# A change to a kernel

A Trainium2 kernel in Tile. Each change is traced through the code before it is run; then its result is given, and at the end why.

## The inputs

From the reference program:

~~~python
D_MODEL = 1024
BATCH = 1
SEQ = 4096
DEPTH = 1
MIX_WIDTH = D_MODEL
A_WIDTH = MIX_WIDTH // 2
A_HEADS = 4
A_HEAD_DIM = A_WIDTH // A_HEADS
CHUNK = 128
CONV_K = 5
B_WIDTH = MIX_WIDTH - A_WIDTH
B_HEAD_DIM = 64
B_Q_HEADS = B_WIDTH // B_HEAD_DIM
B_KV_HEADS = 2
Q_PER_KV = B_Q_HEADS // B_KV_HEADS
WINDOW = 128
BLOCK = 128
N_BUCKETS = 32
MAX_DISTANCE = 128
EPS = 1e-6
NEG_INF = -1e30
IN_COLS = (2 * A_WIDTH + A_WIDTH + A_WIDTH + A_WIDTH + 4 * A_HEADS
           + B_WIDTH + 2 * B_KV_HEADS * B_HEAD_DIM + B_WIDTH)
kernel_name = 'hybrid_mlstm_swa_parallel_heads'
_drawn_inputs = setup_inputs
def setup_inputs(seed: int = 0) -> dict:
    key = jax.random.key(seed)
    ks = jax.random.split(key, 12)
    f32 = jnp.float32
    x = jax.random.normal(ks[0], (BATCH, SEQ, D_MODEL), f32)
    norm_w = 1.0 + 0.02 * jax.random.normal(ks[1], (DEPTH, D_MODEL), f32)
    w_in = jax.random.normal(ks[2], (DEPTH, D_MODEL, IN_COLS), f32) * (D_MODEL ** -0.5)
    conv_w = jax.random.normal(ks[3], (DEPTH, CONV_K, 2 * A_WIDTH), f32) * (CONV_K ** -0.5)
    conv_b = 0.02 * jax.random.normal(ks[4], (DEPTH, 2 * A_WIDTH), f32)
    ig_b = 0.1 * jax.random.normal(ks[5], (DEPTH, 2 * A_HEADS), f32)
    fg_b = (jnp.tile(jnp.linspace(3.0, 6.0, A_HEADS, dtype=f32), 2)[None, :]
            + 0.1 * jax.random.normal(ks[6], (DEPTH, 2 * A_HEADS), f32))
    gate_b = jnp.concatenate([ig_b, fg_b], axis=-1)
    mhn_w = 1.0 + 0.02 * jax.random.normal(ks[7], (DEPTH, A_WIDTH), f32)
    sink = 0.5 * jax.random.normal(ks[8], (DEPTH, B_Q_HEADS), f32)
    rel_bias = 0.5 * jax.random.normal(ks[9], (N_BUCKETS, B_Q_HEADS), f32)
    w_out = jax.random.normal(ks[10], (DEPTH, MIX_WIDTH, D_MODEL), f32) * (MIX_WIDTH ** -0.5)
    final_norm_w = 1.0 + 0.02 * jax.random.normal(ks[11], (D_MODEL,), f32)
    return {'x': x, 'norm_w': norm_w, 'w_in': w_in, 'conv_w': conv_w, 'conv_b': conv_b,
            'gate_b': gate_b, 'mhn_w': mhn_w, 'sink': sink, 'rel_bias': rel_bias,
            'w_out': w_out, 'final_norm_w': final_norm_w}
def setup_inputs(seed=0):
    import zlib
    import numpy as np
    out = dict(_drawn_inputs(seed))
    spreads = {}
    factors = {'norm_w': 3.337,
     'conv_b': 46.183,
     'mhn_w': 23.536,
     'sink': 64.0,
     'rel_bias': 3.081,
     'final_norm_w': 8.004}
    for name, (base, spread) in spreads.items():
        noise = np.random.default_rng([zlib.crc32(name.encode()), seed]).standard_normal(out[name].shape)
        drawn = base * np.exp(spread * noise) if base else spread * noise
        out[name] = jnp.asarray(drawn.astype(out[name].dtype))
    for name, factor in factors.items():
        out[name] = (out[name] * factor).astype(out[name].dtype)
    return out
~~~

## The kernel

This version passes the check below. Parts that the changes do not touch are left out, as marked.

~~~python
import math
from contextlib import ExitStack
import numpy as np
import concourse.bass as bass
import concourse.tile as tile
from concourse import mybir
from concourse.masks import make_identity
F32 = mybir.dt.float32
F32R = mybir.dt.float32r
BF16 = mybir.dt.bfloat16
AF = mybir.ActivationFunctionType
ALU = mybir.AluOpType
PSUM = bass.MemoryType.PSUM
DRAM = bass.MemoryType.DRAM
S = 4096
D = 1024
KT = 8
NH = 4
NCH = 32
# ... lines 20 to 23 left out
def f32(ap):
    return ap.bitcast(F32)
class Ctx:
    pass
def setup(nc, tc, A, es):
    c = Ctx()
    c.nc, c.tc, c.A, c.es = nc, tc, A, es
    c.cp = es.enter_context(tc.tile_pool(name="const", bufs=1))
    c.wp = es.enter_context(tc.tile_pool(name="wgt", bufs=12))
    c.xp = es.enter_context(tc.tile_pool(name="xbuf", bufs=14))
    dp = es.enter_context(tc.tile_pool(name="dram", bufs=1, space=DRAM))
    pp = []
    nb = {"pj": 3, "a": 2, "b": 2, "c": 1}
    c.ps = lambda tag, shape, name: pp[-1].tile(shape, F32, tag=tag, bufs=c.nb[tag], name=name)
    c.nb = nb
    c.psum_es = None
    def psum(nb):
        if c.psum_es is not None:
            c.psum_es.close()
        c.psum_es = ExitStack()
        c.nb = nb
# ... lines 45 to 51 stand in the diff
    c.w_d = dp.tile([2, NCH, NH, 128], F32, name="w_d")
    c.q_d = dp.tile([NCH, 128, 512], F32, name="q_d")
    c.k_d = dp.tile([NCH, 128, 512], F32, name="k_d")
    c.kf_d = dp.tile([NCH, 128, 516], F32, name="kf_d")
    c.v_d = dp.tile([NCH, 128, 516], F32, name="v_d")
    c.cb_d = dp.tile([NCH, 128, 516], F32, name="cb_d")
    c.rs_d = dp.tile([16, 256], F32, name="rs_d")
# ... lines 59 to 66 stand in the diff
    c.nhalf = c.cp.tile([128, 4], F32, name="nhalf")
    nc.gpsimd.memset(c.nhalf, -0.5)
# ... lines 69 to 73 left out
def xtile(c, shape, dt, name):
    return c.xp.tile(shape, dt, tag="x4", name=name)
# ... lines 76 to 78 left out
    st = xtile(c, [128, nk, ncol], F32, name)
    c.nc.sync.dma_start(st, src)
    return st
def load_split(c, dst_h, dst_l, src, k0, nk, ncol, name, scales=None, st=None):
    nc = c.nc
    st = stage(c, src, nk, ncol, name) if st is None else st
# ... lines 85 to 91 left out
def behind(c, ins):
    return c.tc.issue_after(ins.ins) if ins is not None else ExitStack()
def cost(w, f):
    f.cost = w
    return f
# ... lines 97 to 109 left out
    for at, p in sorted(pieces, key=lambda z: z[0]):
# ... lines 111 to 117 left out
    wh, wl, xh, xl = ops
    nc.tensor.matmul(out, wl, xh, start=first, stop=False)
    nc.tensor.matmul(out, wh, xl, start=False, stop=False)
    nc.tensor.matmul(out, wh, xh, start=False, stop=last)
# ... lines 122 to 124 left out
def pass1(c):
    nc, tc, A = c.nc, c.tc, c.A
    NB = 16
    with ExitStack() as es:
        wk = es.enter_context(tc.tile_pool(name="p1", bufs=1, reuse_waits="tile"))
        x_in, LAST = {}, {}
# ... lines 131 to 149 left out
        def norm_both(b):
            norm_sq(b)
            ss, xs = SS.pop(b)
            with tc.high_priority(offset=EV):
                rstd = wk.tile([128, 2], F32, tag="rstd", bufs=2, name=f"rstd{b}")
                nc.vector.tensor_scalar(rstd, ss, 1.0 / D, EPS, ALU.mult, ALU.add)
                ins = nc.gpsimd.tensor_tensor(out=rstd, in0=rstd, in1=c.nhalf[:, 0:2], op=ALU.pow)
# ... lines 157 to 173 left out
        RAW, RSB = {}, {}
# ... lines 175 to 182 left out
        def load_raw(b, h):
            if b >= NB:
                return
            t = xtile(c, [128, 4, 256], F32, f"xraw{b}_{h}")
            LAST["raw"] = nc.sync.dma_start(t, A["xt"][b, :, 4 * h:4 * h + 4, :])
            RAW.setdefault(b, []).append(t)
        def norm_rows(b, after=None):
# ... lines 190 to 200 left out
        def spread(b):
# ... lines 202 to 204 left out
            with behind(c, LAST.get("at")):
                LAST["rsb"] = nc.sync.dma_start(RSB[b], c.rs_d[b].partition_broadcast(128))
        def scale_raw(b):
            with behind(c, LAST.get("pool")):
# ... lines 209 to 214 stand in the diff
                x = RAW[b][kk // 2][:, 2 * (kk % 2):2 * (kk % 2) + 2, :]
                xt = xtile(c, [128, 2, 2, 258], F32R, f"xT{b}_{kk}")
# ... lines 217 to 233 stand in the diff
        rbx = ohb[0:33, 1040:1168]
        nc.gpsimd.memset(rb[32:33, :], 1.0)
        nc.scalar.dma_start(oh, A["onehot"])
        nc.scalar.dma_start(rb[0:32, :], A["rel_bias"])
# ... lines 238 to 288 left out
        KK, Q, V, XT, ST = {}, {}, {}, {}, {}
# ... lines 290 to 301 left out
                st = wk.tile([128, 4], F32, tag="st", bufs=4, name=f"st{sl}")
# ... lines 303 to 329 left out
        PT, AB, OP = {}, {}, {}
# ... lines 331 to 355 left out
                AB[n] = wk.tile([128, 4, 128], F32, tag="ab", bufs=1, name=f"ab{n}")
# ... lines 357 to 379 left out
            def unit(kk):
                tp = c.ps("pj", [128, 2, 256], f"xtp{b}_{kk}")
                for k in range(2):
                    for i in range(2):
                        nc.tensor.transpose(tp[:, k, i * 128:(i + 1) * 128],
                                            xs[i][:, (2 * kk + k) * 128:(2 * kk + k + 1) * 128], c.ident)
                xt = xtile(c, [128, 2, 2, 258], F32R, f"xT{b}_{kk}")
                with tc.high_priority(offset=EV):
                    LAST["cast"] = nc.scalar.copy(xt[:, :, 0, 2:], tp)
                    nc.vector.tensor_tensor(out=xt[:, :, 1, 2:], in0=tp, in1=f32(xt[:, :, 0, 2:]), op=ALU.subtract)
                put(b, kk, xt)
# ... lines 391 to 394 left out
        def kproj(b):
            R = {}
# ... lines 397 to 421 left out
        def vproj(b):
            R = {}
# ... lines 424 to 427 left out
                    R[i] = c.ps("pj", [128, 2, 144], f"vp{n}")
# ... lines 429 to 451 left out
        def qproj(b):
            R = {}
            Q[b] = []
            def unit(m, k, j):
                if k == 0 and j == 0:
                    R["x"] = views(b)
                    R[m] = c.ps("pj", [128, 256], f"qp{b}_{m}")
                (xh, xl), qp = R["x"], R[m]
                w, x = ((1, xh), (0, xl), (0, xh))[j]
                nc.tensor.matmul(qp, wq[k // 2][:, k % 2, w, m * 128:m * 128 + 128], x[k],
                                 start=(k == 0 and j == 0), stop=(k == KT - 1 and j == 2))
                if k < KT - 1 or j < 2:
                    return
                qv = qp.rearrange("p (c q) -> p c q", c=4)
                qt = wk.tile([128, 4, 2, 64], F32R, tag="q", bufs=6, name=f"q{b}_{m}")
                with tc.high_priority(offset=EV):
                    for z in range(2):
                        a = slice(z * 64, z * 64 + 64)
                        o = slice(64 - z * 64, 128 - z * 64)
                        LAST["q"] = nc.scalar.activation(qt[a, :, z, :], qv[a], AF.Copy, scale=0.125)
                    for z in range(2):
                        a = slice(z * 64, z * 64 + 64)
                        o = slice(64 - z * 64, 128 - z * 64)
                        nc.vector.scalar_tensor_tensor(qt[o, :, z, :], qv[a], 0.125, f32(qt[a, :, z, :]),
                                                       ALU.mult, ALU.subtract)
                Q[b].append(qt)
# ... lines 478 to 497 left out
            def unit(n, k, j):
                if k == 0 and j == 0:
                    R[n] = c.ps("pj", [128, 512], f"v2p{n}")
                    if n % 2:
                        T[n // 2] = xtile(c, [128, 2, NH, 129], F32, f"v2t{n}")
                        nc.gpsimd.memset(T[n // 2][:, :, :, 128:129], 1.0)
                h, l = xview7(c, n, k)
                a, m = ((l, 0), (h, 1), (h, 0))[j]
                nc.tensor.matmul(R[n], a, c.w2[0][k // 2][:, k % 2, m, :], start=(k == 0 and j == 0),
                                 stop=(k == KT - 1 and j == 2))
                if k < KT - 1 or j < 2:
                    return
                t = c.v2[n] = T[n // 2][:, n % 2]
                nc.scalar.copy(t[:, :, 0:128], R[n].rearrange("p (h d) -> p h d", h=NH))
                nc.sync.dma_start(c.v_d[n], t.rearrange("p h d -> p (h d)"))
# ... lines 513 to 553 left out
        for b in range(NB - 3):
            if b:
                spread(b + 3)
            with behind(c, rsb3 if b == 1 else None):
                load_rows(b + 4)
            s1 = slot(4 * b + 1)
            A1 = slot(4 * b) + [lambda: norm_rows(b + 4, LAST["act"])]
            A1 += s1[:5] + [lambda: scale_raw(b + 3)] + s1[5:]
# ... lines 562 to 568 stand in the diff
        c.x7 = XT
        pieces = []
        for sl in range(4 * (NB - 3), 4 * NB):
            pieces += slot(sl)
        pieces += [(lambda i=i: att_o(2 * NCH - 1, i)) for i in range(3)]
        hooks = [(2 + 6 * i, lambda i=i: w2_piece(i)) for i in range(16)]
        hooks += [(p, lambda i=i: gate1(c, wk, i)) for i, p in enumerate((52, 54, 55, 57, 58, 60, 64))]
        hooks.sort(key=lambda h: h[0])
        hooks += [(100, lambda: gate2(c, wk)), (113, lambda: gate3(c, wk))]
        for p, f in hooks[::-1]:
            pieces.insert(p, f)
# ... lines 580 to 585 stand in the diff
    c.nc.vector.scalar_tensor_tensor(w[:, k % 2, 1, :], st, s, f32(w[:, k % 2, 0, :]), ALU.mult, ALU.subtract)
def xview7(c, n, k):
    t = c.x7[n // 2][k // 2]
    cs = slice(2 + (n % 2) * 128, 130 + (n % 2) * 128)
# ... lines 590 to 596 left out
        for t, nm in ((cw, "conv_w"), (cb, "conv_b")):
# ... lines 598 to 604 left out
        nc.scalar.activation(e, e, AF.Exp, scale=-1.0)
# ... lines 606 to 642 left out
    for out, src in ((cm[:, 0], a[:, 0]), (backwards(cm[:, 1]), backwards(a[:, 1]))):
        nc.vector.tensor_tensor_scan(out, src, src, -3.0e38, ALU.max, ALU.max)
    cl = c.cp.tile([128, 16], F32, name="cl")
    for i, src in enumerate((b[:, 0, 127:128], b[:, 1, 0:1], cm[:, 0, 127:128], cm[:, 1, 0:1])):
# ... lines 647 to 688 left out
    dp = c.ps("b", [128, 256], "dp")
# ... lines 690 to 723 left out
def load_xt(c, b, off, name, k):
    nc = c.nc
    t0 = b * 512
    lo = max(t0 - off, 0)
    z = lo - (t0 - off)
# ... lines 729 to 735 stand in the diff
    return bass.AP(tensor=t.tensor, offset=t.offset + n + 2 * g * NCH,
                   ap=[t.ap[0], [NCH, 2], [128 + NCH - 1 - 2 * n, 2]])
def pass2(c):
    nc, tc, A = c.nc, c.tc, c.A
    with ExitStack() as es:
        wk = es.enter_context(tc.tile_pool(name="p2", bufs=1, reuse_waits="tile"))
# ... lines 742 to 745 left out
        for j in range(4):
            wqs.append(wk.tile([128, 2, 512], F32, tag="kt", bufs=4, name=f"w2s2{j}"))
# ... lines 748 to 753 left out
        wk.tile([128, NH, 129], F32, tag="v", bufs=4, name="v2_")
        wk.tile([128, 2, 4, 128], F32R, tag="kt", bufs=4, name="kt_")
        C0 = wk.tile([128, NH, 129], F32, tag="C", bufs=2, name="C_init")
        nc.gpsimd.memset(C0, 0.0)
        CB, HL, XB = {NCH - 1: C0}, {}, {}
        VS, KTS, WV, KF, US = dict(c.v2), {}, {}, {}, {}
        def xv(b, k, lo, hi):
            if b < 7:
                return XB[b][k][:, 0, lo:hi], XB[b][k][:, 1, lo:hi]
# ... lines 763 to 795 stand in the diff
                if k == 0 and j == 0:
                    US["v", n] = c.ps("pj", [128, 512], f"v2p{n}")
                vp = US["v", n]
                h, l = xv(b, k, 2 + i * 128, 130 + i * 128)
                a, m = ((l, 0), (h, 1), (h, 0))[j]
                nc.tensor.matmul(vp, a, wv[k // 2][:, k % 2, m, :], start=(k == 0 and j == 0),
                                 stop=(k == KT - 1 and j == 2))
                if k < KT - 1 or j < 2:
                    return
                vt = wk.tile([128, NH, 129], F32, tag="v", bufs=4, name=f"v2_{n}")
                nc.gpsimd.memset(vt[:, :, 128:129], 1.0)
                nc.scalar.copy(vt[:, :, 0:128], vp.rearrange("p (h d) -> p h d", h=NH))
                nc.sync.dma_start(c.v_d[n], vt.rearrange("p h d -> p (h d)"))
                VS[n] = vt
            return [(lambda k=k, j=j: unit(k, j)) for k in range(KT) for j in range(3)]
        def qkproj(b, m):
# ... lines 812 to 815 left out
            R = {}
            def unit(lo, hi, k, j):
# ... lines 818 to 843 left out
                th = wk.tile([128, 512], F32, tag="th", bufs=1, name=f"th{b}_{m}")
                c.qth = nc.scalar.activation(th, acc, AF.Tanh)
                nc.vector.scalar_tensor_tensor(acc, th, 1.0, acc, ALU.add, ALU.mult)
                dst = c.k_d if m >= 4 else c.q_d
                nc.sync.dma_start(dst[4 * b:4 * b + 4, :, h * 128:h * 128 + 128].rearrange("n p t -> p n t"),
                                  acc.rearrange("p (n t) -> p n t", n=4))
                if m >= 4:
                    KTS[b, h] = acc
            return [[[(lambda z=z: unit(*z)) for z in [(lo, hi, k, j) for j in range(3)]] for k in range(KT)]
# ... lines 853 to 864 stand in the diff
            ps = [qkproj(7, m) for m in (1, 2, 3)]
            xb = lambda k: cost(0.0, lambda: XB.setdefault(6, []).append(load_xt(c, 6, 2, "xb", k)))
            out = [u for p in ps for u in flat(p[:-1])]
            out += [xb(k) for k in range(4)]
            for k in range(KT):
# ... lines 870 to 894 left out
        def kvmm(n, hh):
# ... lines 896 to 899 left out
                CB[n - 1] = wk.tile([128, NH, 129], F32, tag="C", bufs=2, name=f"C{n}")
                KF[n] = wk.tile([128, NH, 129], F32, tag="kf", bufs=2, name=f"kf{n}")
            Cn, kf = CB[n - 1], KF[n]
            kv = c.ps("ab"[hh % 2], [128, 2, 129], f"kv{n}_{hh}")
            kt, (wh, wl) = KTS[b, hh], WV[n]
            three_k(nc, kv, (kt[:, 0, i, :], kt[:, 1, i, :], wh[:, hh], wl[:, hh]), True, True)
            c.kfc = nc.scalar.copy(kf[:, hh, :], kv[:, 0, :])
            c.cst = nc.vector.scalar_tensor_tensor(
                Cn[:, hh, :], C[:, hh, :], c.decay[:, 1, hh, NCH - 1 - n:NCH - n], kv[:, 1, :],
                ALU.mult, ALU.add)
# ... lines 910 to 936 stand in the diff
                    gate4(c)
                    rnorm(c)
# ... lines 939 to 945 left out
            fill = flat(qkproj(b, 0))
            if b == 7:
                fill.append(cost(0.0, lambda: (gate5(c), weigh(n3))))
# ... lines 949 to 982 stand in the diff
    xT = c.XZ
    R, nxt = {}, []
    def unit(pr, k, i):
        if k == 0:
            R[i] = c.ps("pj", [128, 512], f"zbp{b}_{2 * pr + i}")
        ps = R[i]
        g = 2 * pr + i
        w = wb[k // 2][:, k % 2, :, g * 128:g * 128 + 128]
        three_k(nc, ps, (w[:, 0, :], w[:, 1, :], xT[k][:, 0, :], xT[k][:, 1, :]), k == 0, k == KT - 1)
        if pr and i and b < 7:
            nxt.append(load_xt(c, b + 1, 0, "xc", k))
            c.XZ = nxt
        if k < KT - 1:
            return
        t, at = tiles(f"{b}_{g}")
        nc.sync.dma_start(at, c.at_d[4 * b:4 * b + 4, :, g * 128:g * 128 + 128].rearrange("n p t -> p n t"))
        tv = t.rearrange("p n t -> p (n t)")
        nc.scalar.activation(tv, ps, AF.Tanh, scale=0.5)
        nc.vector.scalar_tensor_tensor(tv, tv, 1.0, ps, ALU.add, ALU.mult)
        nc.vector.tensor_mul(tv, tv, at.rearrange("p n t -> p (n t)"))
        nc.gpsimd.dma_start(c.y_d[4 * b:4 * b + 4, :, 4 + g, :].rearrange("n p t -> p n t"), t)
    if pairs:
        seq = [(pr, k, i) for pr in range(2) for k in range(KT) for i in range(2)]
    else:
        seq = [(pr, k, i) for pr in range(2) for i in range(2) for k in range(KT)]
    return [(lambda z=z: unit(*z)) for z in seq]
def pass3(c):
# ... lines 1010 to 1038 stand in the diff
            load_split(c, w[:, :, 0, :], w[:, :, 1, :], win_src(c, 2 * j, 2, 2560, 512), 2 * j, 2, 512, f"w3s{j}")
            c.w3.append(w)
        def decays(n):
# ... lines 1042 to 1044 left out
            for d in range(2):
# ... lines 1046 to 1048 left out
                with behind(c, TZ.get("t")):
                    for h in range(NH):
                        nc.scalar.activation(e[:, d, h, :], e[:, d, h, :], AF.Exp, bias=tmone(c, 0, d, h, n),
                                             scale=-1.0)
        def scores(n):
            L = Ls[n]
            e = L["e"]
            sp = c.ps("c", [128, NH, 128], f"S{n}")
            for h in range(NH):
                nc.tensor.matmul(sp[:, h, :], L["k"][:, h, :], L["q"][:, h, :], start=True, stop=True)
# ... lines 1059 to 1065 stand in the diff
        def weigh_q(n):
            if n >= NCH:
                return
# ... lines 1069 to 1075 stand in the diff
            num = NUM[n, h // 2]
            for d in range(2):
                out = num[:, i, d * 129:d * 129 + 129]
                nc.tensor.matmul(out, L["w"][:, d, h, :], C[:, h, d, :], start=True, stop=False)
# ... lines 1080 to 1085 left out
            hs = HS[n]
# ... lines 1087 to 1097 left out
            to, zs = OZ["o", n], OZ["z", n]
# ... lines 1099 to 1105 left out
            for h in range(NH):
                nc.vector.scalar_tensor_tensor(hs[:, h, :], hs[:, h, :], ss[:, h:h + 1], zs[:, h, :],
# ... lines 1108 to 1201 stand in the diff
            while n and stream:
                u = stream.pop(0)
# ... lines 1204 to 1226 stand in the diff
            fill = take(42)
# ... lines 1228 to 1246 stand in the diff
            interleave(fill, pieces)
    tail(c)
def out_prep(c, wk, t):
    nc, A = c.nc, c.A
    st = [xtile(c, [128, D], F32, f"wos{t}_{i}") for i in range(2)]
# ... lines 1252 to 1254 left out
        nc.scalar.activation(st[i], st[i], AF.Copy, scale=c.ws[:, t:t + 1] if i == 0 else 0.5)
# ... lines 1256 to 1264 left out
    for i, src in enumerate((b11, t2, b21, t1, t3)):
        out_split(c, wk, i, t, src)
def out_late(c, wk, t):
    st = xtile(c, [128, 2, 512], F32, f"wol{t}")
# ... lines 1269 to 1284 left out
        nc, A = c.nc, c.A
        self.c, self.wk, self.j = c, wk, j
# ... lines 1287 to 1304 left out
        c, wk, j = self.c, self.wk, self.j
# ... lines 1306 to 1317 left out
        nc, wk, j = self.c.nc, self.wk, self.j
# ... lines 1319 to 1331 left out
        src = (lambda: a11, lambda: self.s2, lambda: a12, lambda: self.s1, lambda: self.s[:, 0],
               lambda: self.s[:, 1], lambda: a22)[i]()
# ... lines 1334 to 1340 left out
        split = j == NCH // 2 - 1 and i == 6
        a, w = self.ops[i], c.w4[i]
        for lo, hi in ((0, 256), (256, 512)) if split else ((0, 512),):
            p = self.b[lo] = c.ps("pj", [128, 512], f"o{i}_{j}_{lo}")[:, 0:hi - lo]
# ... lines 1345 to 1352 left out
        nc, wk, j = self.c.nc, self.wk, self.j
# ... lines 1354 to 1357 left out
        def add(x, v):
            self.dve = nc.vector.tensor_add(x, p, v)
# ... lines 1360 to 1401 left out
    nc, tc, A = c.nc, c.tc, c.A
    c.psum({"pj": 8})
    with ExitStack() as es:
        wk = es.enter_context(tc.tile_pool(name="p4", bufs=1, reuse_waits="tile"))
        c.w4 = [[] for _ in range(7)]
        c.act = None
        c.ws = wk.tile([128, 4], F32, name="ws")
# ... lines 1409 to 1451 left out
        LAST = {}
# ... lines 1453 to 1476 left out
        after = OutPair(c, wk, 1)
# ... lines 1478 to 1502 left out
def body(nc, tc, A):
    with ExitStack() as es:
# ... lines 1505 to 1510 stand in the diff
            pass3(c)
            c.psum_es.close()
def host(x, norm_w, w_in, conv_w, conv_b, gate_b, mhn_w, sink, rel_bias, w_out, final_norm_w):
    a = lambda t: np.ascontiguousarray(np.asarray(t))
    w_in = a(w_in)[0]
# ... lines 1516 to 1541 left out
    arrays, A = {}, {}
    for name, a in host(**inputs).items():
        arrays[name] = a
        A[name] = nc.dram_tensor(name, a.shape, mybir.dt.from_np(a.dtype), kind="ExternalInput").ap()
# ... lines 1546 to 1550 left out
~~~

## The check

Each version is built for the chip and then run in the instruction-level simulator with its race detector on. The run must end, and the outputs must be finite and agree with the reference within bounds. A version can fail by a data race, a semaphore race, a deadlock, NaN or inf, wrong values, a read of memory that it has not written, or a refusal by the build. The simulator fills memory that was never written with NaN and refuses most reads of bytes that still belong to an earlier tile. Tile gives a tile its slot at its first write; tiles of one tag take their slots in the order in which the code first writes them, while other ready work may be reordered; a deadlock over slots is found when the kernel is built. The race detector takes semaphore waits and drains, with what follows from them, as order. Queue order serves between TensorE's matmuls and transposes, except in the row-tile case below; on another engine it does not order a compute instruction's write after an earlier compute instruction's read, whatever the distance. It also counts as data races, when nothing orders them, two engines on one PSUM bank and 32-partition quadrant, reads included; two matmuls from different row tiles of one tiling mode into one bank and quadrant; and two Pool instructions in which different Q7 cores both read or both write the same 16 partitions, the cores being counted from each operand's start partition. A wait on an engine's compute instruction covers its earlier compute instructions. Most reads of SBUF or PSUM bytes last written under another tensor's name are refused, padding included.

## Change 1, to the kernel above

~~~diff
--- before.py
+++ after.py
@@ -45,7 +45,7 @@
         pp.append(c.psum_es.enter_context(tc.tile_pool(name=f"psum{len(pp)}", bufs=1, space=PSUM, reuse_waits="tile")))
     c.psum = psum
     psum(nb)
-    c.xT_d = dp.tile([2, KT, 128, S], F32, name="xT_d")
+    c.xT_d = dp.tile([KT // 2, 128, 4, S], F32, name="xT_d")
     c.at_d = dp.tile([NCH, 128, 512], F32, name="at_d")
     c.bv_d = dp.tile([8, 32, 512], F32, name="bv_d")
     c.m_d = dp.tile([2, NCH, NH, 128], F32, name="m_d")
@@ -59,8 +59,9 @@
     c.r_d = dp.tile([NCH, 2, 4, 128], F32, name="r_d")
     c.bt_d = dp.tile([4, 128, 2, 512], F32, name="bt_d")
     c.y_d = dp.tile([NCH, 128, KT, 128], F32, name="y_d")
-    c.xo_d = dp.tile([NCH // 2, 7, 128, 512], F32, name="xo_d")
-    c.wt_d = dp.tile([7, 2, 128, 2, 512], F32, name="wt_d")
+    c.xo_d = dp.tile([NCH // 2, 4, 128, 4, 256], F32, name="xo_d")
+    c.x0_d = dp.tile([2, 2, 128, 4, 256], F32, name="x0_d")
+    c.wt_d = dp.tile([7, 2, 128, 2, 2, 512], F32, name="wt_d")
     c.ident = c.cp.tile([128, 128], F32, name="ident")
     make_identity(nc, c.ident)
     c.nw = c.cp.tile([128, KT], F32, name="nw")
@@ -209,6 +210,8 @@
                 for x in RAW[b]:
                     nc.gpsimd.tensor_tensor(out=x, in0=x, in1=RSB[b].unsqueeze(1).broadcast_to([128, 4, 256]),
                                             op=ALU.mult)
+                for h, x in enumerate(RAW[b]):
+                    nc.gpsimd.dma_start(c.xo_d[b, h], x)
         def splits(b):
             XT[b] = []
             def unit(kk):
@@ -217,17 +220,18 @@
                 nc.scalar.copy(xt[:, :, 0, 2:], x)
                 LAST["pool"] = nc.gpsimd.tensor_tensor(out=xt[:, :, 1, 2:], in0=x, in1=f32(xt[:, :, 0, 2:]), op=ALU.subtract)
                 put(b, kk, xt)
-                if kk % 2:
-                    load_raw(b + 1, kk // 2)
-            return [cost(0.0, lambda kk=kk: unit(kk)) for kk in range(4)]
+            def sums():
+                LAST["pool"] = block_sums(c, RAW[b])
+                for h, x in enumerate(RAW[b]):
+                    nc.gpsimd.dma_start(c.xo_d[b, 2 + h], x)
+                    load_raw(b + 1, h)
+            return [cost(0.0, lambda kk=kk: unit(kk)) for kk in range(4)] + [cost(0.0, sums)]
         def put(b, kk, xt):
             t0 = b * 256
             if b == NB - 2:
                 nc.vector.tensor_copy(xt[:, :, :, 0:2], f32(XT[b - 1][kk][:, :, :, 256:258]))
-            for z in range(2):
-                q = nc.sync if b < 3 else nc.gpsimd
-                q.dma_start(c.xT_d[z, 2 * kk:2 * kk + 2, :, t0:t0 + 256].rearrange("k p t -> p k t"),
-                            f32(xt[:, :, z, 2:]))
+            q = nc.sync if b < 3 else nc.gpsimd
+            q.dma_start(c.xT_d[kk, :, :, t0:t0 + 256], f32(xt[:, :, :, 2:]).rearrange("p k z t -> p (k z) t"))
             XT[b].append(xt)
         ohb = c.wp.tile([128, 1168], F32, tag="w8", name="ohb")
         oh, bsb, rb = ohb[0:33, 0:512], ohb[:, 512:1024], ohb[0:33, 1024:1032]
@@ -562,7 +566,7 @@
             A2 = slot(4 * b + 2) + slot(4 * b + 3)
             interleave(qproj(b + 1), A1)
             f2, tu = kproj(b + 2) + vproj(b + 2), splits(b + 3)
-            for p, u in zip((12, 20, 28, 36)[::-1], tu[::-1]):
+            for p, u in zip((8, 15, 22, 29, 33)[::-1], tu[::-1]):
                 f2.insert(p, u)
             interleave(f2, A2)
         w2_stage(0)
@@ -580,6 +584,13 @@
         fill = qproj(NB - 2) + kproj(NB - 1) + vproj(NB - 1) + qproj(NB - 1) + v2_units(range(31, 27, -1))
         interleave(fill, pieces)
         sinks()
+def block_sums(c, r):
+    nc = c.nc
+    (a, d), (b, e) = [(x[:, :, 0:128], x[:, :, 128:256]) for x in r]
+    nc.gpsimd.tensor_tensor(out=a, in0=a, in1=d, op=ALU.subtract)
+    nc.gpsimd.tensor_tensor(out=d, in0=d, in1=e, op=ALU.add)
+    nc.gpsimd.tensor_tensor(out=e, in0=e, in1=a, op=ALU.subtract)
+    return nc.gpsimd.tensor_tensor(out=b, in0=b, in1=e, op=ALU.subtract)
 def w2_split(c, w, st, k):
     s = c.nw[:, k:k + 1]
     c.nc.scalar.activation(w[:, k % 2, 0, :], st, AF.Copy, scale=s)
@@ -729,7 +740,7 @@
     t = xtile(c, [128, 2, 512 + off], F32R, f"{name}{b}_{k}")
     if z:
         nc.gpsimd.memset(f32(t[:, :, 0:z]), 0.0)
-    nc.sync.dma_start(f32(t[:, :, z:]), c.xT_d[:, k, :, lo:t0 + 512].rearrange("z p t -> p z t"))
+    nc.sync.dma_start(f32(t[:, :, z:]), c.xT_d[k // 2, :, 2 * (k % 2):2 * (k % 2) + 2, lo:t0 + 512])
     return t
 def tmpair(c, kind, n, g):
     t = c.TM[:, kind]
@@ -763,33 +774,67 @@
             i, lo, hi = (14, lo, hi) if hi <= 258 else (15, lo - 256, hi - 256)
             t = c.x7[i][k // 2][:, k % 2]
             return t[:, 0, lo:hi], t[:, 1, lo:hi]
-        def xunit(b, z):
-            i, kk = divmod(z, 4)
-            j = 2 * b + i
-            u = xtile(c, [128, 8, 128], F32, f"u{j}_{kk}")
-            add = lambda o, x, y, op: nc.gpsimd.tensor_tensor(out=o, in0=x, in1=y, op=op)
-            for k, sl in ((kk, slice(0, 8, 7)), (kk + 4, slice(2, 7, 4))):
-                h, l = [f32(v).rearrange("p (e t) -> p e t", e=2) for v in xv(b, k, 2 + 256 * i, 258 + 256 * i)]
-                add(u[:, sl, :], h, l, ALU.add)
-            add(u[:, 3], u[:, 7], u[:, 6], ALU.add)
-            add(u[:, 1], u[:, 3], u[:, 0], ALU.subtract)
-            add(u[:, 4], u[:, 0], u[:, 7], ALU.subtract)
-            add(u[:, 5], u[:, 2], u[:, 1], ALU.subtract)
-            nc.gpsimd.dma_start(c.xo_d[j, :, :, kk * 128:kk * 128 + 128].rearrange("i p t -> p i t"), u[:, 0:7])
+        def xunit(j):
+            r, h = [], {}
+            def load():
+                for i in range(2):
+                    r.append(xtile(c, [128, 4, 256], F32, f"u{j}_{i}"))
+                    for z in range(2):
+                        nc.sync.dma_start(r[i][:, 2 * z:2 * z + 2], c.xT_d[2 * i + z, :, 0:4:2, 256 * j:256 * j + 256])
+            def whole():
+                for i in range(2):
+                    for z in range(2):
+                        nc.gpsimd.dma_start(r[i][:, 2 * z:2 * z + 2], c.xT_d[2 * i + z, :, 1:4:2, 256 * j:256 * j + 256],
+                                            accum_op=ALU.add)
+            def keep(t):
+                for i in range(2):
+                    nc.gpsimd.dma_start(c.xo_d[j, t + i], r[i])
+            def sums():
+                block_sums(c, r)
+                if j:
+                    keep(2)
+            def high(i):
+                h[i] = xtile(c, [128, 4, 256], F32R, f"uh{i}")
+                nc.scalar.copy(h[i], r[i])
+                nc.gpsimd.dma_start(c.x0_d[i, 0], f32(h[i]))
+            def low(i):
+                nc.vector.tensor_tensor(out=r[i].bitcast(F32R), in0=r[i], in1=f32(h[i]), op=ALU.subtract)
+                nc.gpsimd.dma_start(c.x0_d[i, 1], r[i])
+            if j:
+                return [load, whole, lambda: keep(0), sums]
+            return [load, whole, sums] + [f for i in range(2) for f in (lambda i=i: high(i), lambda i=i: low(i))]
         def wunit(z):
             t, g = divmod(z, 4)
-            u = xtile(c, [128, 8, 128], F32, f"wu{t}_{g}")
-            add = lambda o, x, y, op: nc.gpsimd.tensor_tensor(out=o, in0=x, in1=y, op=op)
-            for k, sl in ((t, slice(0, 8, 7)), (t + 4, slice(2, 6, 3))):
-                src = A["w_in"][k * 128:k * 128 + 128, 1536:2560].rearrange("p (e f) -> p e f", e=2)
-                nc.sync.dma_start(u[:, sl, :], src[:, :, g * 128:g * 128 + 128])
-                nc.scalar.activation(u[:, sl, :], u[:, sl, :], AF.Copy, scale=c.nw[:, k:k + 1])
-            add(u[:, 3], u[:, 7], u[:, 0], ALU.subtract)
-            add(u[:, 1], u[:, 5], u[:, 3], ALU.subtract)
-            add(u[:, 4], u[:, 5], u[:, 7], ALU.subtract)
-            add(u[:, 6], u[:, 2], u[:, 1], ALU.subtract)
-            nc.gpsimd.dma_start(c.wt_d[:, t // 2, :, t % 2, g * 128:g * 128 + 128].rearrange("i p f -> p i f"), u[:, 0:7])
-        WU = list(range(16))
+            T = {}
+            def store(x, a):
+                nc.gpsimd.dma_start(c.wt_d[:, t // 2, :, t % 2, a, g * 128:g * 128 + 128].rearrange("i p f -> p i f"), x)
+            def load():
+                u = T["u"] = xtile(c, [128, 8, 128], F32, f"wu{t}_{g}")
+                for k, sl in ((t, slice(0, 8, 7)), (t + 4, slice(4, 6))):
+                    src = A["w_in"][k * 128:k * 128 + 128, 1536:2560].rearrange("p (e f) -> p e f", e=2)
+                    nc.sync.dma_start(u[:, sl, :], src[:, :, g * 128:g * 128 + 128])
+            def sums():
+                u = T["u"]
+                for k, sl in ((t, slice(0, 8, 7)), (t + 4, slice(4, 6))):
+                    nc.scalar.activation(u[:, sl, :], u[:, sl, :], AF.Copy, scale=c.nw[:, k:k + 1])
+                nc.vector.tensor_sub(u[:, 2], u[:, 7], u[:, 0])
+                nc.vector.tensor_sub(u[:, 1], u[:, 5], u[:, 2])
+                nc.vector.tensor_sub(u[:, 3], u[:, 5], u[:, 7])
+                nc.vector.tensor_sub(u[:, 6], u[:, 4], u[:, 1])
+                h = T["h"] = xtile(c, [128, 7, 128], F32R, f"wh{t}_{g}")
+                nc.scalar.copy(h, u[:, 0:7])
+                store(f32(h), 0)
+            def low():
+                u, h = T["u"], T["h"]
+                nc.vector.tensor_tensor(out=u[:, 0:7].bitcast(F32R), in0=u[:, 0:7], in1=f32(h), op=ALU.subtract)
+                store(u[:, 0:7], 1)
+            return [load, sums, low]
+        SIDE = [xunit(2), xunit(1), xunit(0)] + [wunit(z) for z in range(16)]
+        SIDE = [f for u in SIDE for f in u]
+        def side(k=1):
+            for _ in range(k):
+                if SIDE:
+                    SIDE.pop(0)()
         def vproj(n):
             b, i = n // 4, n % 4
             def unit(k, j):
@@ -853,12 +898,20 @@
                     for lo, hi in parts]
         def flat(parts):
             return [u for p in parts for k in p for u in k]
+        def seam(k):
+            op = lambda i: (lambda: c.ops0.setdefault(i, operand0(c, i)))
+            w = lambda i, j: (lambda: opweights(c, i, j))
+            ld = lambda nm: (lambda: load_scan(c, 0, (nm,)))
+            return ([op(1)], [op(2), w(4, 0)], [op(3)], [ld("e"), w(4, 1)], [ld("w")], [ld("cc"), w(5, 0)], [op(4)],
+                    [w(5, 1)])[k]
         def last_two(b):
             p2, p3 = qkproj(b, 2), qkproj(b, 3)
             out = flat(p2[:-1]) + flat(p3[:-1])
             for k in range(KT):
                 out += p2[-1][k] + p3[-1][k]
-                if b:
+                if b == 0:
+                    out += [cost(0.0, f) for f in seam(k)]
+                else:
                     out.append(cost(0.0, lambda k=k: XB.setdefault(b - 1, []).append(load_xt(c, b - 1, 2, "xb", k))))
             return out
         def last_three():
@@ -910,27 +963,25 @@
             if hh == NH - 1:
                 nc.gpsimd.dma_start(c.kf_d[n], kf.rearrange("p h d -> p (h d)"))
         for b in range(7, -1, -1):
-            XU = [lambda z=z, b=b: xunit(b, z) for z in range(8)]
-            def more(w):
-                if XU:
-                    XU.pop(0)()
-                if w and WU and 0 < b < 7:
-                    wunit(WU.pop(0))
             for pair in () if b == 7 else ((3, 2), (1, 0)):
                 vu = [vproj(4 * b + i) for i in pair]
                 for k in range(KT):
                     for u in vu[0][3 * k:3 * k + 3] + vu[1][3 * k:3 * k + 3]:
                         u()
-                more(False)
+                    if b and k % 2:
+                        side()
             if b == 0:
+                assert not SIDE
+                c.ops0 = {0: operand0(c, 0)}
                 for i in range(2):
                     for j in range(2):
                         opweights(c, i, j)
             for m in range(4, 8):
-                for u in flat(qkproj(b, m)):
+                us = flat(qkproj(b, m))
+                for i, u in enumerate(us):
                     u()
-                if b < 7:
-                    more(m % 2)
+                    if 0 < b < 7 and i % 12 == 11 and m < 7:
+                        side()
                 if b == 7 and m in (5, 6):
                     w2q((0, 1) if m == 5 else (2, 3))
                 if b == 7 and m == 6:
@@ -949,34 +1000,44 @@
             fill += last_three() if b == 7 else flat(qkproj(b, 1)) + last_two(b)
             at = [((8, 16, 28, 38)[h] / 96, lambda h=h, b=b: ktp(b, h)) for h in range(NH)]
             if b == 0:
-                def w1(i, j, late):
-                    with behind(c, c.kta if late == 0 else c.kfc), behind(c, c.ktv if late == 0 else c.cst):
-                        opweights(c, i, j)
-                at += [(37 / 96, lambda: [opweights(c, 2, j) for j in range(2)])]
-                at += [((39 + 8 * z) / 96, lambda z=z: w1(3, z, z)) for z in range(2)]
-                at += [((60 + 10 * z) / 96, lambda z=z: w1(4 + z // 2, z % 2, 1)) for z in range(3)]
+                at += [((4 + 8 * z) / 96, lambda z=z: opweights(c, 2 + z // 2, z % 2)) for z in range(4)]
             k0 = 44 if b == 7 else 34
             at += [((k0 + (96 - k0) * (4 * (n3 - n) + hh) / 16) / 96, lambda n=n, hh=hh: kvp(n, hh))
                    for n in range(n3, n3 - 4, -1) for hh in range(NH)]
-            if b == 7:
-                at += [((52 + 4 * z) / 96, lambda: more(False)) for z in range(8)]
-            else:
-                at += [(z / 96, lambda: more(True)) for z in (5, 20)]
             place(fill, at)
-            if b == 0:
-                opweights(c, 5, 1)
-                c.x0 = XB[0]
 def opweights(c, i, j, pool=None):
     nc = c.nc
     if pool is None:
         w = wtile(c, [128, 2, 2, 512], f"wt{i}_{j}")
     else:
         w = pool.tile([128, 2, 2, 512], F32R, tag="wx", bufs=2, name=f"wt{i}_{j}")
-    st = xtile(c, [128, 2, 512], F32, f"ws{i}_{j}")
-    nc.sync.dma_start(st, c.wt_d[i, j])
-    nc.scalar.copy(w[:, :, 0, :], st)
-    nc.vector.tensor_sub(w[:, :, 1, :], st, f32(w[:, :, 0, :]))
+    nc.sync.dma_start(f32(w), c.wt_d[WORD[i], j])
     c.wt[i].append(w)
+WORD = (0, 1, 2, 3, 5, 4, 6)
+OPT = ((0, 0), (3, 1), (2, 1), (2, 0), (3, 0), (1, 0), (1, 1))
+def operand0(c, i):
+    t = xtile(c, [128, 4, 2, 128], F32R, f"op{i}")
+    h, e = OPT[i]
+    for z in range(2):
+        if h < 2:
+            c.nc.sync.dma_start(f32(t[:, 2 * z:2 * z + 2]).rearrange("p k a t -> p (k a) t"),
+                                c.xT_d[2 * h + z, :, :, 128 * e:128 * e + 128])
+        else:
+            c.nc.sync.dma_start(f32(t[:, :, z, :]), c.x0_d[h - 2, z, :, :, 128 * e:128 * e + 128])
+    return t
+def load_scan(c, n, names):
+    r = c.Ls.setdefault(n, {})
+    for nm in names:
+        if n >= NCH:
+            continue
+        if nm == "cc":
+            t = r[nm] = xtile(c, [128, NH, 2, 129], F32, f"CC{n}")
+            c.nc.sync.dma_start(t[:, :, 1, :], c.cb_d[n].rearrange("p (h d) -> p h d", h=NH))
+            continue
+        e = r[nm] = xtile(c, [128, 2, NH, 128], F32, f"{nm.upper()}{n}")
+        for d in range(2):
+            m = (c.m_d if nm == "e" else c.w_d)[d, n if d == 0 else NCH - 1 - n].rearrange("h t -> (h t)")
+            c.nc.sync.dma_start(e[:, d].rearrange("p h t -> p (h t)"), m.partition_broadcast(128))
 def zunits(c, tiles, b, pairs=True):
     nc = c.nc
     wb = c.w3
@@ -1010,29 +1071,23 @@
     nc, tc, A = c.nc, c.tc, c.A
     with ExitStack() as es:
         wk = es.enter_context(tc.tile_pool(name="p3", bufs=1, reuse_waits="tile"))
-        c.psum({"pj": 2, "n": 2, "c": 1, "y": 1})
-        Ls, CCs, OZ, HS, NUM, OPS = {}, {}, {}, {}, {}, {}
+        c.psum({"pj": 3, "n": 2, "c": 1})
+        Ls, OZ, HS, NUM, OPS, RAW = c.Ls, {}, {}, {}, {}, {}
         TZ = {}
         def small(tag, bufs, name):
             return wk.tile([128, NH, 128], F32, tag=tag, bufs=bufs, name=name)
+        BUFS = {"k": 1, "q": 2, "kf": 1, "v": 2}
         def load(n, names):
-            r = Ls.setdefault(n, {})
             for nm in names:
                 if n >= NCH:
                     continue
-                if nm in "ew":
-                    e = r[nm] = xtile(c, [128, 2, NH, 128], F32, f"{nm.upper()}{n}")
-                    for d in range(2):
-                        m = (c.m_d if nm == "e" else c.w_d)[d, n if d == 0 else NCH - 1 - n].rearrange("h t -> (h t)")
-                        nc.sync.dma_start(e[:, d].rearrange("p h t -> p (h t)"), m.partition_broadcast(128))
-                    continue
-                if nm == "cc":
-                    t = CCs[n] = xtile(c, [128, NH, 2, 129], F32, f"CC{n}")
-                    nc.sync.dma_start(t[:, :, 1, :], c.cb_d[n].rearrange("p (h d) -> p h d", h=NH))
+                if nm not in BUFS:
+                    load_scan(c, n, (nm,))
                     continue
                 d = {"q": c.q_d, "k": c.k_d, "kf": c.kf_d, "v": c.v_d}[nm]
                 w = 129 if nm in ("kf", "v") else 128
-                t = r[nm] = wk.tile([128, NH, w], F32, tag="l" + nm, bufs=2 if nm == "v" else 1, name=f"l{nm}{n}")
+                t = wk.tile([128, NH, w], F32, tag="l" + nm, bufs=BUFS[nm], name=f"l{nm}{n}")
+                Ls.setdefault(n, {})[nm] = t
                 TZ[nm, n] = nc.sync.dma_start(t.rearrange("p h d -> p (h d)"), d[n])
         def zweights(j):
             w = wtile(c, [128, 2, 2, 512], f"w3_{j}")
@@ -1059,7 +1114,7 @@
             for d in range(2):
                 c.em = nc.vector.tensor_mul(e[:, d], sp, e[:, d])
         def state(n):
-            CN, CC = CCs[n + 1], CCs[n]
+            CN, CC = Ls[n + 1]["cc"], Ls[n]["cc"]
             for h in range(NH):
                 nc.vector.scalar_tensor_tensor(CN[:, h, 0, :], CC[:, h, 0, :], c.decay[:, 0, h, n:n + 1],
                                                Ls[n]["kf"][:, h, :], ALU.mult, ALU.add)
@@ -1069,7 +1124,7 @@
             w, q = Ls[n]["w"], Ls[n]["q"]
             nc.vector.tensor_tensor(out=w, in0=w, in1=q.unsqueeze(1).broadcast_to([128, 2, NH, 128]), op=ALU.mult)
         def heads(n, h):
-            L, C = Ls[n], CCs[n]
+            L, C = Ls[n], Ls[n]["cc"]
             i = h % 2
             if i == 0:
                 NUM[n, h // 2] = c.ps("n", [128, 2, 512], f"num{n}_{h}")
@@ -1108,94 +1163,106 @@
                                                ALU.mult, ALU.mult)
         def yout(n):
             hs = HS.pop(n)
-            yp = c.ps("y", [128, NH, 128], f"yp{n}")
+            yp = c.ps("c", [128, NH, 128], f"yp{n}")
             for h in range(NH):
                 nc.tensor.transpose(yp[:, h, :], hs[:, h, :], c.ident)
-            ya = small("th", 1, f"ya{n}")
+            ya = small("ya", 1, f"ya{n}")
             nc.scalar.copy(ya, yp)
             nc.gpsimd.dma_start(c.y_d[n][:, 0:4, :], ya)
-        def op_load(g):
-            j, i = divmod(g, 7)
-            if j >= NCH // 2 or (j == 0 and i in (0, 2)):
+        def raw(j, t):
+            if j >= NCH // 2:
                 return
-            t = OPS[g] = small("xr", 2, f"xr{j}_{i}")
-            nc.sync.dma_start(t.rearrange("p k t -> p (k t)"), c.xo_d[j, i])
-        def op_split(g):
-            if g not in OPS:
+            x = RAW[j, t] = xtile(c, [128, 4, 256], F32, f"r{j}_{t}")
+            if t:
+                nc.sync.dma_start(x, c.xo_d[j, t])
+            else:
+                nc.sync.dma_start(x[:, :, 0:128], c.xo_d[j, 0, :, :, 0:128])
+        def split(j, i):
+            if i == 7:
+                j, i = j + 1, 0
+            if j >= NCH // 2:
                 return
-            st = OPS[g]
-            t = OPS[g] = xtile(c, [128, 2, 4, 128], F32R, f"op{g}")
-            nc.scalar.copy(t[:, 0], st)
-            (nc.gpsimd if g % 7 % 2 else nc.vector).tensor_tensor(out=t[:, 1], in0=st, in1=f32(t[:, 0]),
-                                                                   op=ALU.subtract)
-        def operand(g, z, k):
-            if g in (0, 2):
-                return c.x0[k + 2 * g][:, z, 2:130]
-            return OPS[g][:, z, k, :]
+            if j == 0:
+                if i > 4:
+                    c.ops0[i] = operand0(c, i)
+                OPS[0, i] = c.ops0[i]
+                return
+            t, e = OPT[i]
+            x = RAW[j, t][:, :, 128 * e:128 * e + 128]
+            op = OPS[j, i] = xtile(c, [128, 4, 2, 128], F32R, f"op{j}_{i}")
+            nc.scalar.copy(op[:, :, 0, :], x)
+            (nc.gpsimd if i % 2 else nc.vector).tensor_tensor(out=op[:, :, 1, :], in0=x, in1=f32(op[:, :, 0, :]),
+                                                              op=ALU.subtract)
         def pair(j):
-            P, T = {}, {}
+            P = {}
             n = 2 * j
+            f = lambda t: t.rearrange("p h d -> p (h d)")
+            def new(nm, m):
+                t = OZ[nm, m] = small("oz", 6, f"{nm}{m}")
+                return f(t)
+            def silu(m):
+                z = OZ["z", m]
+                th = small("th", 1, f"th{m}")
+                TZ["t"] = nc.scalar.activation(th, z, AF.Tanh, scale=0.5)
+                nc.vector.scalar_tensor_tensor(z, th, 1.0, z, ALU.add, ALU.mult)
             def evict(i):
-                p = P[i]
-                f = lambda t: t.rearrange("p h d -> p (h d)")
-                def silu(m):
-                    z = OZ["z", m]
-                    th = small("th", 1, f"th{m}")
-                    TZ["t"] = nc.scalar.activation(th, z, AF.Tanh, scale=0.5)
-                    nc.vector.scalar_tensor_tensor(z, th, 1.0, z, ALU.add, ALU.mult)
+                p = P.pop(i)
+                get = lambda nm, m: f(OZ[nm, m])
+                add = nc.vector.tensor_add
                 with tc.high_priority(offset=EV):
                     if i == 0:
-                        OZ["z", n] = small("z", 3, f"z{n}")
+                        nc.scalar.copy(new("o", n), p)
                     elif i == 1:
-                        T["u"] = small("u", 1, f"u{j}")
+                        add(new("o", n + 1), p, get("o", n))
+                    elif i == 2:
+                        add(new("z", n), p, get("o", n + 1))
+                    elif i == 3:
+                        add(new("z", n + 1), p, get("z", n))
+                        add(get("o", n + 1), p, get("o", n + 1))
                     elif i == 4:
-                        OZ["z", n + 1] = small("z", 3, f"z{n + 1}")
-                    elif i in (2, 6):
-                        o = OZ["o", n + i // 4] = small("o", 2, f"o{n + i // 4}")
-                    z, u = f(OZ["z", n]), f(T["u"]) if i else None
-                    if i == 0:
-                        nc.scalar.copy(z, p)
-                    elif i == 4:
-                        nc.vector.tensor_add(f(OZ["z", n + 1]), p, z)
-                        nc.vector.tensor_add(u, p, u)
+                        add(get("z", n), p, get("z", n))
                     else:
-                        dst, src = {1: (u, z), 2: (f(o) if i == 2 else 0, z), 3: (z, u), 5: (z, z),
-                                    6: (f(o) if i == 6 else 0, u)}[i]
-                        nc.vector.tensor_add(dst, p, src)
-                    if i in (2, 6):
+                        o = get("o", n + i - 5)
+                        add(o, p, o)
                         TZ["t"] = nc.scalar.activation(o, o, AF.Tanh, scale=0.5)
-                if i in (4, 5):
-                    silu(n + (5 - i))
+                if i in (3, 4):
+                    silu(n + 4 - i)
             def mm(i, k, a):
-                g = 7 * j + i
                 if k == 0 and a == 0:
                     P[i] = c.ps("pj", [128, 512], f"P{j}_{i}")
                 z, m = ((1, 0), (0, 1), (0, 0))[a]
-                nc.tensor.matmul(P[i], operand(g, z, k), c.wt[i][k // 2][:, k % 2, m, :],
+                nc.tensor.matmul(P[i], OPS[j, i][:, k, z, :], c.wt[i][k // 2][:, k % 2, m, :],
                                  start=k == 0 and a == 0, stop=k == 3 and a == 2)
                 if k == 3 and a == 2:
                     evict(i)
+            def ahead(i):
+                split(j, i + 1)
+                if i == 2 and j:
+                    raw(j, 1)
+                elif i == 3:
+                    raw(j + 1, 0)
+                elif i == 5:
+                    raw(j + 1, 3)
+                elif i == 6:
+                    raw(j + 1, 2)
             out = []
             for i in range(7):
-                g = 7 * j + i
-                out.append(cost(0.0, lambda g=g: op_load(g + 3)))
                 us = [(lambda z=(i, k, a): mm(*z)) for k in range(4) for a in range(3)]
-                us.insert(4, cost(0.0, lambda g=g: op_split(g + 1)))
+                us.insert(4, cost(0.0, lambda i=i: ahead(i)))
                 out += us
             return out
-        load(0, ("k", "q"))
-        for nm, b in (("u", 1), ("o", 2), ("z", 3), ("th", 1), ("hs", 2)):
-            small(nm, b, nm)
-        op_load(1)
-        load(0, ("e", "w", "cc", "v", "kf"))
-        nc.gpsimd.memset(CCs[0][:, :, 0, :], 0.0)
         for j in range(2):
             opweights(c, 6, j, wk)
+        for nm, b in (("oz", 6), ("lk", 1), ("lq", 2)):
+            small(nm, b, nm)
+        load(0, ("k", "v", "kf", "q"))
+        nc.gpsimd.memset(Ls[0]["cc"][:, :, 0, :], 0.0)
         TZ["t"] = c.qth
         with behind(c, TZ["q", 0]):
             load(1, ("e", "w", "cc"))
         decays(0)
         weigh_q(0)
+        OPS[0, 0] = c.ops0[0]
         stream = [u for j in range(NCH // 2) for u in pair(j)]
         def take(n):
             out = []
@@ -1204,23 +1271,21 @@
                 n -= getattr(u, "cost", 1.0) > 0
                 out.append(u)
             return out
-        for u in take(72):
+        for u in take(60):
             u()
-        load(1, ("v",))
-        load(2, ("e", "cc"))
+        load(1, ("v", "q"))
         scores(0)
-        load(1, ("q", "k"))
+        load(1, ("k",))
         with behind(c, c.em):
             state(0)
             load(1, ("kf",))
             weigh_q(1)
         def ztiles(nm):
-            return [small(g, b, g + nm) for g, b in (("o", 2), ("z", 3))]
+            return [small("oz", 6, f"{g}z{nm}") for g in "ab"]
         zs = []
         for n in range(NCH):
             m = n + 1
-            load(n + 2, ("w", "v"))
-            load(n + 3, ("e", "cc"))
+            load(n + 2, ("cc", "e", "w", "q"))
             if n + 2 < NCH:
                 state(m)
             load(n + 2, ("kf",))
@@ -1228,19 +1293,19 @@
             if n == NCH - 2:
                 c.XZ = [load_xt(c, 0, 0, "xc", k) for k in range(KT)]
                 zs = zunits(c, ztiles, 0)
-                fill, zs = fill + zs[:30], zs[30:]
+                fill, zs = fill + zs[:12], zs[12:]
             if m == NCH:
                 fill = zs
             pieces = [lambda: decays(m), lambda: None]
             pieces += [(lambda h=h: heads(n, h)) for h in range(NH)]
-            pieces.append(lambda: weigh_q(m) if m > 1 else None)
+            pieces.append(lambda: (load(n + 2, ("v",)), weigh_q(m) if m > 1 else None))
             if n:
                 pieces.append(lambda: yout(n - 1))
             if m < NCH:
-                pieces.append(lambda: (scores(m), load(n + 2, ("q", "k"))))
+                pieces.append(lambda: (scores(m), load(n + 2, ("k",))))
+                pieces.append(lambda: None)
             else:
-                pieces += [lambda: yout(n)]
-            pieces.append(lambda: None)
+                pieces += [lambda: None] * 6 + [lambda: yout(n)] + [lambda: None] * 2
             if n == NCH - 3:
                 for i in range(4):
                     pieces.insert(3 * i + 1, lambda i=i: zweights(i))
@@ -1505,6 +1570,7 @@
         c = setup(nc, tc, A, es)
         c.w3, c.w4, c.XR = [], [], {}
         c.wt = [[] for _ in range(7)]
+        c.Ls = {}
         with tc.manual_schedule(engines={mybir.EngineType.PE}):
             pass1(c)
             pass2(c)
~~~

### Trace

Step 1. Hunks in order.
- DRAM: `xT_d` becomes [4,128,4,S]. `xo_d` becomes [16,4,128,4,256]. `x0_d` is new, and `wt_d` gains a high/low axis.
- Pass 1: `scale_raw` and `sums` store raw and summed blocks, `block_sums` is in place on Pool, and `put` uses one DMA.
- `load_xt` is re-indexed.
- Pass 2: `xunit(j)` covers j = 2, 1, 0 with an accumulating DMA. `wunit` has three stages, `SIDE` queues them, and `seam` loads operands and chunk 0 scan tiles early.
- `opweights` loads split weights. `WORD`, `OPT`, `operand0` and `load_scan` are new.
- Pass 3: PSUM becomes pj 3, n 2, c 1. Tag `oz` has 6 slots, `raw`/`split` replace `op_load`/`op_split`, evictions are reordered, and the prelude is 60 units, not 72.
- Tail: `zs[:12]`, and yout moves to tag c. `c.Ls` is created in `body`.

Step 2. Layout of `xT_d`. `put` merges "p k z t -> p (k z) t". In a [2,2,258] tile the k stride is 516 = 2·258, so the merge is legal, and index 2k+z is stored. `load_xt` reads `2 * (k % 2):2 * (k % 2) + 2` of row k//2, which is the pair z = 0, 1 of that k. This agrees.

Step 3. Are the sums right? With r0 = [A11|A21] and r1 = [A12|A22]:
- a = A11−A21 (S3) and d = A21+A22 (S1).
- e = A22−a = A21+A22−A11 (S2), and b = A12−S2 (S4).

So slab 2 is [S3|S1] and slab 3 is [S4|S2]. `OPT` gives A11, S2, S1, S3, S4, A12, A22.

Weights: u2 = B12−B11, u1 = B22−u2, u3 = B22−B12, u6 = B21−u1, with u4 = B21 and u5 = B22. `WORD` maps i=4 to slot 5 (B22) and i=5 to slot 4 (B21), which match S4 and A12.

Evictions:
- o_n = P0, o_{n+1} = P0+P1, and z_n = that + P2.
- z_{n+1} = z_n+P3, and o_{n+1} += P3.
- z_n += P4, o_n += P5, o_{n+1} += P6.

These are the four blocks of the product. Values hold.

Step 4. Who writes `xo_d` and `x0_d`? Pass 1 stores j = 3..15, as `splits(b + 3)` runs for b = 0..12. `xunit` stores j = 1, 2 in all four slabs. j = 0 goes to `x0_d`, and `raw` only asks for j ≥ 1. `raw(j,0)` fills columns 0:128, and only `(0, 0)` reads that slab. No unwritten read.

Step 5. The accumulating DMA is on `nc.gpsimd` with F32 on both sides. The Trainium skill allows accumulate only on the software path and warns that the earlier DMA's semaphore must be awaited. Both DMAs write the same tile region, so the tracked write-after-write supplies that wait.

Step 6. Is `SIDE` empty at b = 0? It holds 4+4+7+48 = 63 entries. Each b from 6 to 1 has 8 calls in vproj. `i % 12 == 11` for m = 4..6 gives 6 more if a projection has 24 units (its part list is left out). 14·6 = 84 ≥ 63, so the assert holds.

Step 7. Does `load_scan(c, 0, ("cc",))` read `cb_d[0]` after its store? The store is in left-out lines. `kvp(1,3)` stands at 76.6/96 and `kvp(0,0)` at 80.5/96. `seam(5)` comes after 84 of 96 units with one part, later with more. Nothing printed contradicts the order.

Step 8. PSUM in pass 3: 3 + 2·2 + 1 = 8 banks. Tag c alternates yp(n−1) and S(m), each drained by its own copy or multiply. `oz`: four tiles per pair. z of the next pair is first written at about unit 18 of an odd chunk, when the previous chunk has dropped its two. The wk tags exchange z3+o2+u1+xr2 (8 tiles) for oz6+ya1+one lq (8), so space is level.

Step 9. The 14 slots of tag `x4` in steady state. At chunk n, E, W and CC of n, n+1, n+2 take 9.
- Chunk 1, `ahead(2)`: raw13, raw12, op12, op13, raw11 make 14. raw12 frees right after the split.
- Chunk 2, `ahead(6)`: op16, raw20, op20, raw23, raw22 make 14, and raw20 frees likewise.

Each fits without needing anything later in the code.

Step 10. The end, n = 30. Units used before it: 60 + 42·30 = 1320, which is unit 60 of pair 15. P4 is done and `ahead(4)` has written op(15,5). P5 and P6 remain. The `ahead(5)` that runs `split(15, 6)` is still inside `fill`, popped but not called.

Live in `x4`: E, W, CC of 30 and of 31 (6), raw(15,1), which `OPT[6] = (1, 1)` still needs, and op(15,5). That is 8, leaving 6 free. Chunk 32 adds nothing.

Then `c.XZ = [load_xt(c, 0, 0, "xc", k) for k in range(KT)]` runs at once and claims 8 slots, before `interleave(fill, pieces)` calls anything. XZ0..XZ5 get slots. XZ6, XZ7 and, behind them in first-write order, op(15,6) need three more.

Step 11. Can three slots come free?
- op(15,5) frees after P5: one, for XZ6.
- raw(15,1) frees only after the copies that write op(15,6), which is third in line.
- W30 and CC30 are read by `heads(30, h)` for every h. E30, multiplied in place by `c.em`, should be read there too, though those lines are left out. They free only after `heads(30, 3)`.
- The tiles of chunk 31 free later still.

So XZ7 and op(15,6) need `heads(30, 3)` on TensorE. PE order is the code's (`manual_schedule` for PE). Fill is 24 + 12 = 36 counted units and there are 10 pieces, with `heads(30, 3)` the sixth. The body of `interleave` is left out, but an even spread puts that piece near unit 18 to 22. P6 starts at unit 12 and its first matmul reads `OPS[15, 6]`. It therefore sits ahead of `heads(30, 3)` and waits for op(15,6), which waits for a slot that only `heads(30, 3)` gives. The cycle closes.

Step 12. Did the old order have this? There 72 + 42·30 = 1332 left only P6, with op(15,6) already split in P5. Live was 6 + 1, so XZ7 alone waited, for P6, which depended on nothing behind it. The shorter prelude moved one more `x4` allocation behind the eight loads. Trimming to `zs[:12]` keeps k = 6, 7 out of chunk 30 but does not move op(15,6).

Step 13. Remaining place: pass 1 `x4`. In the loop, two XT groups of 4, two raw tiles and up to three `pt` tiles make 13 of the 14, and `load_raw` waits on stores that need nothing later. Closed.

Step 14. Weighing: arithmetic, layout and banks hold. The fault is the slot cycle at chunk 30, independent of timing because first-write order and PE order are both fixed. It should be met as a slot deadlock when the kernel is built. The remaining doubt is the unseen spacing in `interleave`.

Verdict before the run: it deadlocks (chance of passing: 12 in 100).

### Result

The version deadlocked.

~~~text
DeadlockException: Deadlock detected!
Tile xc0_7_18751 (needed by I-18752, InstDMACopy from kernel.py::743) is waiting for a slot of tag 'x4' of pool 'xbuf' (bufs=14); all of that tag's slots are held by CC30_18375, CC31_18541, E30_18377, E31_18543, W30_18380, W31_18546, r15_1_18599, xc0_0_18737, xc0_1_18739, xc0_2_18741, xc0_3_18743, xc0_4_18745, xc0_5_18747, xc0_6_18749.
If the tiles on a line above must be live at the same time, raise bufs= for their tag or give some of them another tag.
  line 1613, in kernel: with tile.TileContext(nc, schedule_with_timeline_sim=True) as tc:
~~~

## Trying a fix

Steps 10 and 11 found this: `xc0_7` waits while six scan tiles of chunks 30 and 31, `r15_1` and `xc0_0` to `xc0_6` hold all 14 `x4` slots. The repair tried here lets the last operand, op(15,6), precede `xc0_6` and `xc0_7`, first used in chunk 31.

~~~diff
--- before.py
+++ after.py
@@ -1292,8 +1292,9 @@
             fill = take(42)
             if n == NCH - 2:
-                c.XZ = [load_xt(c, 0, 0, "xc", k) for k in range(KT)]
+                c.XZ = [load_xt(c, 0, 0, "xc", k) for k in range(KT - 2)]
                 zs = zunits(c, ztiles, 0)
                 fill, zs = fill + zs[:12], zs[12:]
             if m == NCH:
+                c.XZ += [load_xt(c, 0, 0, "xc", k) for k in range(KT - 2, KT)]
                 fill = zs
             pieces = [lambda: decays(m), lambda: None]
~~~

Eight live tiles and six loads make 14; op(15,6) then takes the slot of op(15,5) after P5, needing no later head. `zs[:12]` reads only k = 0 to 5, and `+=` extends the list that `zunits` holds before k = 6 is read. In chunk 31 three scan tiles and eight inputs leave three slots. The risk is a second fault behind this one, in left-out tail lines or among the races that the build had hidden. Chance of passing: 77 in 100.

The patched version passed the check.

The run confirms that the build orders the patched version and that the check passes; it was not run on a chip. The patch cures the fault: op(15,6) no longer stands behind a full set of input loads. It gives up the early place of two loads, `xc0_6` and `xc0_7`, which now wait for chunk 31's code. The rest of the change stays, and the printed code shows no other place to mend.

## Why change 1 failed

The deciding rule is the check's statement that tiles of one tag are first written in code order: a load emitted at once goes ahead of any tile whose unit is only popped into `fill`. The same load line stood in the passing kernel. There the 72-unit prelude left only P6, op(15,6) was already split, and no raw block lay in `x4`.

On a chip. The build stops while the instructions are being ordered, so no program exists and nothing reaches a chip.

The trace in hindsight. The forecast was right. Steps 10 and 11 decided it, and their census holds. Step 11's doubt over E30 is narrowed: the message shows `E30` still held, though the lines that read it stay unprinted.

Step 11 guessed `interleave`'s spacing ("near unit 18 to 22"). Step 6's 24 units per projection, step 7's store of `cb_d[0]` and step 13's pass 1 count also rest on left-out lines. The patched version keeps the places of steps 6, 7 and 13 unchanged and passes, so under this check those three doubts are closed.

To carry over. When a change shifts how many stream units run before a batch of loads emitted at once, or adds tiles to the tag of those loads, recount that tag's live tiles at the batch, and look for any tile first written after it that must be filled before the holders can be released.
